# A change to a kernel

A Trainium2 kernel in Tile for eight cores. Each change is traced through the code before it is run; then its result is given, and at the end why.

## The inputs

From the reference program:

~~~python
D_MODEL = 1024
BATCH = 1
SEQ = 256
DEPTH = 2
N_MIXERS = 2
HEAD_DIM = 64
MIX_WIDTH = D_MODEL
MEM_HEADS = 4
MEM_WIDTH = MEM_HEADS * HEAD_DIM
TOK_WIDTH = MIX_WIDTH - MEM_WIDTH
MEM_LEN = 256
S5_GROUP_CH = 16
S5_GROUPS = TOK_WIDTH // S5_GROUP_CH
S5_STATE = 64
DT_MIN = 0.001
DT_MAX = 0.1
MOBA_HEADS = TOK_WIDTH // HEAD_DIM
MOBA_BLOCK = 256
MOBA_TOPK = 3
Q_CHUNK = 32
FFN_HIDDEN = -(-(8 * D_MODEL) // (3 * 256)) * 256
N_S5_LAYERS = (DEPTH + 1) // 2
N_MOBA_LAYERS = DEPTH // 2
RMS_EPS = 1e-6
NEG_INF = -1e30
kernel_name = "hybrid_s5_moba_memory_trunk"
~~~

The reference program's inputs, by name, type and shape, before any split over the cores:

~~~text
x: bfloat16 [1, 256, 1024]
mem: bfloat16 [1, 256, 1024]
mem_norm_g: bfloat16 [1024]
w_mem_kv: bfloat16 [1024, 512]
mix_norm_g: bfloat16 [2, 1024]
s5_w_in: bfloat16 [1, 1024, 1024]
s5_lambda_re: bfloat16 [1, 48, 64]
s5_lambda_im: bfloat16 [1, 48, 64]
s5_log_dt: bfloat16 [1, 48]
s5_b_re: bfloat16 [1, 48, 64, 16]
s5_b_im: bfloat16 [1, 48, 64, 16]
s5_c_re: bfloat16 [1, 48, 16, 64]
s5_c_im: bfloat16 [1, 48, 16, 64]
s5_d: bfloat16 [1, 768]
s5_w_glu: bfloat16 [1, 768, 768]
s5_b_glu: bfloat16 [1, 768]
moba_w_in: bfloat16 [1, 1024, 2560]
w_out: bfloat16 [2, 1024, 1024]
ffn_norm_g: bfloat16 [2, 1024]
w_gate: bfloat16 [2, 1024, 2816]
w_up: bfloat16 [2, 1024, 2816]
w_down: bfloat16 [2, 2816, 1024]
final_norm_g: bfloat16 [1024]
~~~

## The kernel

This version passes the check below. Parts that the changes do not touch are left out, as marked.

~~~python
import numpy as np
import concourse.bass as bass
import concourse.tile as tile
from concourse import mybir
from concourse.masks import make_identity
BF = mybir.dt.bfloat16
F16 = mybir.dt.float16
F32 = mybir.dt.float32
ALU = mybir.AluOpType
ACTF = mybir.ActivationFunctionType
AX = mybir.AxisListType
ET = mybir.EngineType
ALL = ("core_a", "core_b", "hbm")
GROUPS = [list(range(8))]
EPS = 1e-6
MAGIC = 12582912.0
TWO_PI = 6.283185307179586
# ... lines 18 to 23 stand in the diff
        "s5_b_re": (None, ALL, None, None),
        "s5_b_im": (None, ALL, None, None),
        "s5_c_re": (None, ALL, None, None),
        "s5_c_im": (None, ALL, None, None),
        "s5_d": (None, ALL),
        "s5_w_glu": (None, None, ALL),
# ... lines 30 to 57 left out
def kernel(tc, ins, outs):
    nc = tc.nc
    V, A, P, T, S = nc.vector, nc.scalar, nc.gpsimd, nc.tensor, nc.sync
    out = outs[0]
    core_tab = nc.inline_tensor(_core_table(), name="core_tab")
    lane_tab = nc.inline_tensor(_lane_table(), name="lane_tab")
    x = ins["x"][0]
    mem = ins["mem"][0]
    def after(dma, ins_):
        if ins_ is not None:
            tc.add_manual_dep(dma.ins, ins_.ins.name, mybir.DependencyInfo(mybir.DependencyClass.Sync, mybir.DependencyReason.DATA), reason="load pacing")
        return dma
# ... lines 70 to 74 left out
    ):
        def sb(shape, dt, name):
            return sp.tile(shape, dt, name=name)
        def rot(shape, dt, tag, bufs=2):
            return rp.tile(shape, dt, name=tag, tag=tag, bufs=bufs)
        def ps_mm(shape, name, dt=F32):
            return pp.tile(shape, dt, name=name, tag="mm", bufs=4)
        def ps_tp(shape, name, dt=BF):
            return pp.tile(shape, dt, name=name, tag="tp", bufs=3)
        def ps_sm(shape, name, dt=F32):
# ... lines 85 to 97 stand in the diff
        bglu = sb([96, 1], BF, "bglu")
        gfr = sb([4, 256], BF, "gfr")
        win = wp.tile([128, 8, 160], BF, name="win")
        wkv = wp.tile([128, 8, 96], BF, name="wkv")
        wglu = wp.tile([96, 8, 96], BF, name="wglu")
        wo = [wp.tile([128, 8, 128], BF, name=f"wo{l}") for l in range(2)]
        wgu = [wp.tile([128, 8, 2, 352], BF, name=f"wgu{l}") for l in range(2)]
        wd = [wp.tile([128, 3, 1024], BF, name=f"wd{l}") for l in range(2)]
        ctab = wp.tile([128, 202], F32, name="ctab")
# ... lines 107 to 179 stand in the diff
        P.iota(ntab[:, 0:4], [[-1, 4]], base=3, channel_multiplier=0, allow_small_or_imprecise_dtypes=True)
        P.iota(ntab[:, 4:9], [[1, 5]], base=0, channel_multiplier=0, allow_small_or_imprecise_dtypes=True)
        P.iota(ntab[:, 9:73], [[4, 64]], base=0, channel_multiplier=0, allow_small_or_imprecise_dtypes=True)
        gm = wp.tile([128, 2], F32, name="gm")
# ... lines 184 to 188 left out
        mhalf = wp.tile([128, 2], F32, name="mhalf")
# ... lines 190 to 195 left out
        for ri in range(2):
# ... lines 197 to 199 left out
        sel4 = wp.tile([4, 128], BF, name="sel4")
        V.tensor_copy(sel4[:].rearrange("p (b q) -> p b q", b=4), ident[0:4, 0:4].unsqueeze(2).to_broadcast([4, 4, 32]))
        identh = wp.tile([128, 128], F16, name="identh")
        V.tensor_copy(identh[:], ident[:])
        nident = wp.tile([128, 128], F16, name="nident")
        V.tensor_scalar_mul(nident[:], ident[:], -1.0)
        identf = wp.tile([128, 128], F32, name="identf")
# ... lines 207 to 212 stand in the diff
        ag_s = [[sb([128, 8, 1], F32, f"ag_s{l}{h}") for h in range(2)] for l in range(3)]
# ... lines 214 to 220 stand in the diff
        ):
            sem_of = {id(t): s for t, s in zip(recvs, cc_.sems)}
            def gather(dst, src):
                s = sem_of[id(dst)]
                inc = cc_.remote_dma_broadcast_einops(dst[:], src, remote_sem=s, repeat="R p f -> S p R f")
                cc_.wait_inc(s, inc, acquire=[dst[:]])
            def alltoall(dst, src, pat, **kw):
                s = sem_of[id(dst)]
                inc = cc_.remote_dma_broadcast_einops(dst[:], src, remote_sem=s, rearrange=pat, **kw)
                cc_.wait_inc(s, inc, acquire=[dst[:]])
            def rstd_from(ss, r):
# ... lines 232 to 263 stand in the diff
            V.tensor_copy(lam[:].rearrange("p a b -> p (a b)"), rT[:])
            ld = sb([128, 2, 3], F32, "ld")
            V.tensor_tensor(ld[:], lam[:], dt[:].unsqueeze(1).to_broadcast([128, 2, 3]), op=ALU.mult)
            mag = sb([128, 3, 9], F32, "mag")
            V.tensor_tensor(mag[:], ld[:, 0, :].unsqueeze(2).to_broadcast([128, 3, 9]),
                            ntab[:, 0:9].unsqueeze(1).to_broadcast([128, 3, 9]), op=ALU.mult)
            A.activation(mag[:].rearrange("p a b -> p (a b)"), mag[:].rearrange("p a b -> p (a b)"), ACTF.Exp)
# ... lines 271 to 293 stand in the diff
            P.memset(m4[:, :, :, 0:1], 0.0)
            bd = sb([128, 2, 3, 32], BF, "bd")
            P.tensor_tensor(bd[:].rearrange("p r a (g c) -> p (r a) g c", g=2),
                            bc[:].rearrange("p r a c -> p (r a) c").unsqueeze(2).to_broadcast([128, 6, 2, 16]),
                            gm[:].unsqueeze(1).unsqueeze(3).to_broadcast([128, 6, 2, 16]), op=ALU.mult)
# ... lines 299 to 301 left out
            P.tensor_tensor(dsum[:], den[:, 0], den[:, 1], op=ALU.add)
            pw = sb([128, 2, 3, 9], F32, "pw")
            V.tensor_tensor(pw[:], tr[:], mag[:].unsqueeze(1).to_broadcast([128, 2, 3, 9]), op=ALU.mult)
            w1p = {}
            pairs = {"ir": (1, 0), "rr": (0, 0), "ii": (1, 1), "ri": (0, 1)}
# ... lines 307 to 324 stand in the diff
                wps = ps_mm([128, 3, 128], f"w1ps{ri}")
                for q in range(3):
                    T.matmul(wps[:, q], w1p[a][:, q].rearrange("p j c -> p (j c)"), identh[:], start=True, stop=False)
                    T.matmul(wps[:, q], w1p[b][:, q].rearrange("p j c -> p (j c)"), idn[:], start=False, stop=True)
                A.copy(w1[ri][:].rearrange("p a n -> p (a n)"), wps[:].rearrange("p a n -> p (a n)"))
            make_w1(0)
            make_w1(1)
            V.tensor_copy(cc[:, :, 1, :], cc[:, :, 0, :])
# ... lines 333 to 345 stand in the diff
            P.tensor_tensor(fq[:], nm[:], lp[:, 1:2].to_broadcast([128, 2, 3]), op=ALU.mult)
            ff = sb([128, 2, 3], F32, "ff")
            P.tensor_tensor(ff[:, 0], fp[:, 0], fq[:, 1], op=ALU.add)
            P.tensor_tensor(ff[:, 1], fp[:, 1], fq[:, 0], op=ALU.subtract)
            qa = sb([128, 2, 3, 5], F32, "qa")
            qb = sb([128, 2, 3, 5], F32, "qb")
            qn = sb([128, 2, 3, 5], F32, "qn")
            P.tensor_tensor(qa[:], pw[:, :, :, 4:9], ff[:, 0].unsqueeze(1).unsqueeze(3).to_broadcast([128, 2, 3, 5]), op=ALU.mult)
# ... lines 354 to 379 stand in the diff
                            gm[:].unsqueeze(1).unsqueeze(3).to_broadcast([128, 6, 2, 16]), op=ALU.mult)
            cw = {}
            def make_cw(key, eng):
                qr, cr = {"ii": (1, 1), "rr": (0, 0), "ri": (0, 1), "ir": (1, 0)}[key]
                cw[key] = sb([128, 3, 5, 32], F32, "cw_" + key)
                eng.tensor_tensor(cw[key][:], qn[:, qr].unsqueeze(3).to_broadcast([128, 3, 5, 32]),
# ... lines 386 to 417 stand in the diff
            ec = ek[:, 0].unsqueeze(1).to_broadcast([128, 2, 3, 64])
            es = ek[:, 1:3]
            f1 = lambda t: t[:].rearrange("p r a k -> p (r a k)")
# ... lines 421 to 430 left out
            V.tensor_tensor(p1[:, :, :, 1:65], w[:], ec, op=ALU.mult)
            V.tensor_tensor(p2[:, :, :, 1:65], w[:], es, op=ALU.mult)
            for q in range(3):
                for ri in range(2):
                    for j in range(4):
                        T.matmul(tps[32 * j:32 * j + 32, q], bd[:, ri, q, :],
# ... lines 437 to 444 stand in the diff
                ks = slice(32 * h, 32 * h + 32)
                y = ps_mm([128, 128], f"y{h}")
                steps = [dtoe, toe, (0, p1, 0), (1, p1, 1), (1, p2, 0), (0, p2, 1)]
                for i in range(4):
                    for si, st in enumerate(steps):
                        for q in range(3):
                            o = y[32 * q:32 * q + 32, 32 * i:32 * i + 32]
                            if st is dtoe or st is toe:
                                T.matmul(o, st[:, q, 32 * i:32 * i + 32], U[:, q, h, :],
                                         start=(si == 0), stop=False, tile_position=(0, 32 * q))
                            else:
                                wi, src, part = st
                                T.matmul(o, cfa[wi][:, q, 4 + i, :], src[:, part, q, ks],
                                         start=False, stop=(si == 5), tile_position=(0, 32 * q))
                A.activation(y_own[h][:], y[0:96, :], ACTF.Gelu)
# ... lines 460 to 495 stand in the diff
                A.activation(pr[:, 0:nk], s_in, ACTF.Exp, bias=bias, scale=scale, accum_out=rs[:])
                V.reciprocal(rs[:], rs[:])
                V.tensor_scalar_mul(pr[:, 0:nk], pr[:, 0:nk], rs[:])
                return pr
            def flip(pr, nk, tag, ev):
                n = nk // 128
                tp = ps_tp([128, 2, 128], "tp_" + tag, F16)
                for k in range(n):
                    T.transpose(tp[:, k, :], pr[:, 128 * k:128 * k + 128], identh[:])
# ... lines 505 to 521 stand in the diff
                    T.matmul(z[:], wglu[:, k, :], ag_y[h][:, k, :], start=(k == 0), stop=(k == 7))
                th = rot([96, 128], F32, "th")
                A.activation(th[:], z[:], ACTF.Tanh, bias=bh[:], scale=0.5)
                pT = flip(prm0[h], 256, "m", V)
                mo = ps_mm([128, 128], f"mo{h}")
                for k in range(2):
                    T.matmul(mo[96:128, :], vm[:, k, :], pT[:, k, :], start=(k == 0), stop=(k == 1), tile_position=(0, 96))
# ... lines 529 to 535 stand in the diff
                for i, (lhs, rhs) in enumerate(terms):
                    T.matmul(acc[:], lhs, rhs, start=(i == 0), stop=False)
                for k in range(8):
                    T.matmul(acc[:], wo[l][:, k, :], ag_m[l][h][:, k, :], start=False, stop=(k == 7))
                return acc
            def share_x(acc, g, dst, l, h):
                snd = rot([128, 128], F16, "snd", 4)
                d = A.mul(snd[:], acc[:], g)
                gather(dst, snd[:])
                A.copy(hi[l][h][:], acc[:])
                sq = rot([128, 128], BF, "sq")
                V.tensor_tensor(sq[:], hi[l][h][:], hi[l][h][:], op=ALU.mult)
                ssp = ps_sm([128, 1], f"ssp{l}{h}")
                T.matmul(ssp[:], sq[:], ones1[:], start=True, stop=True)
# ... lines 550 to 556 stand in the diff
                ss = rot([128, 1], F32, "ss", 3)
                V.tensor_reduce(ss[:], src[:].rearrange("p r o -> p (r o)"), axis=AX.X, op=ALU.add)
                r = rot([128, 1], F32, "rcol", 3)
                rstd_from(ss[:], r[:])
                return r
            def gate_up(l, h, src, ssrc):
# ... lines 563 to 580 left out
            def hid_T(hid):
                hT = rot([128, 3, 128], F16, "hT")
                tp = ps_tp([128, 2, 128], "tp_hid", F16)
# ... lines 584 to 590 left out
            def down(l, h, hT, extra=None):
                part = rot([128, 1024], F16, "part")
                for c in range(4):
                    dn = ps_mm([128, 256], f"do{l}{h}{c}")
                    for j, (o, n) in enumerate(HT):
                        T.matmul(dn[:], hT[0:n, j], wd[l][0:n, j, 256 * c:256 * c + 256], start=(j == 0), stop=(j == 2 and extra is None))
                    if extra is not None:
                        T.matmul(dn[:], extra, place[:, 2 * c:2 * c + 2].rearrange("p a q -> p (a q)"), start=False, stop=True)
                    if c % 2 == 0:
                        A.copy(part[:, 256 * c:256 * c + 256], dn[:])
                    else:
# ... lines 602 to 638 stand in the diff
                rq = rot([128, 2], F32, "rq")
                V.tensor_scalar_mul(rq[:, 0:1], r[:], -0.125)
                V.tensor_scalar_mul(rq[:, 1:2], r[:], 0.125)
                pj = ps_mm([128, 416], f"pj{h}")
                for k in range(8):
                    T.matmul(pj[:], xk(src, k), wmo[:, k, :], start=(k == 0), stop=(k == 7))
                qk = rot([128, 256], F16, "qk")
                V.tensor_scalar_mul(qk[:, 0:128], pj[:, 0:128], rq[:, 0:1])
# ... lines 647 to 652 stand in the diff
                V.tensor_copy(qT[h][:], tqk[:, 0])
                A.copy(kT[:, 128 * h:128 * h + 128], tqk[:, 1])
                tqm = ps_sm([64, 128], f"tqm{h}")
                T.transpose(tqm[:], qm[:], identf[:])
                qmT = rot([64, 128], F32, "qmT")
                A.copy(qmT[:], tqm[:])
                nk = 128 * (h + 1)
                prs = []
                ss_ = []
                for a in range(2):
# ... lines 663 to 676 stand in the diff
                for a in range(2):
                    for k in range(h + 1):
                        T.matmul(ao[0:96, :], va[a][:, k, :], pts[a][:, k, :], start=(n == 0), stop=(n == 2 * h + 1))
                        n += 1
                pT = flip(prm, 256, "m", V)
                for k in range(2):
# ... lines 683 to 694 stand in the diff
            def last_b(h):
                x3 = ps_mm([128, 256], f"x3_{h}")
                for q in range(4):
                    T.matmul(x3[32 * q:32 * q + 32, :], selb[:], rs_1[h][:, 256 * q:256 * q + 256], start=True, stop=True, tile_position=(0, 32 * q))
                sq = rot([128, 256], BF, "sq3")
# ... lines 700 to 710 left out
                for q in range(4):
                    dst = out[0, 128 * h:128 * h + 128, 256 * q:256 * q + 256].rearrange("(r a j) f -> a j r f", r=2, j=4)
                    (S if q % 2 else A).dma_start(out=dst, in_=ag_o[h][32 * q:32 * q + 16].rearrange("a (j r) f -> a j r f", j=4))
            hid = gate_up(1, 0, ag_x[2][0], ag_s[2][0])
            last_a(0, hid)
            hid = gate_up(1, 1, ag_x[2][1], ag_s[2][1])
# ... lines 717 to 721 stand in the diff
~~~

## The check

Each version is built for the chip and then run in the instruction-level simulator with its race detector on. The run must end, and the outputs must be finite and agree with the reference within bounds. A version can fail by a data race, a semaphore race, a deadlock, NaN or inf, wrong values, a read of memory that it has not written, or a refusal by the build. The simulator fills memory that was never written with NaN and refuses most reads of bytes that still belong to an earlier tile. Tile gives a tile its slot at its first write; tiles of one tag take their slots in the order in which the code first writes them, while other ready work may be reordered; a deadlock over slots is found when the kernel is built.

## Change 1, to the kernel above

~~~diff
--- before.py
+++ after.py
@@ -18,6 +18,7 @@
 HT = ((0, 128), (128, 128), (256, 96))
 def input_shard_spec():
     return {
+        "mem": (None, ALL, None),
         "s5_lambda_re": (None, ALL, None),
         "s5_lambda_im": (None, ALL, None),
         "s5_log_dt": (None, ALL),
@@ -85,13 +86,11 @@
             return pp.tile(shape, dt, name=name, tag="sm", bufs=1)
         def kcols(w, start, n):
             return w.rearrange("(k p) n -> p k n", p=128)[:, :, bass.ds(start, n)]
-        x_sb = sb([128, 2, 1024], BF, "x_sb")
-        m_sb = sb([128, 2, 1024], BF, "m_sb")
+        xm = sb([64, 1024], BF, "xm")
+        xo = sb([128, 2, 128], BF, "xo")
         prow = sb([6, 128], BF, "prow")
         ldt = sb([2, 3], BF, "ldt")
-        grow = sb([16, 128], BF, "grow")
-        mrow = sb([8, 128], BF, "mrow")
-        frow = sb([2, 128], BF, "frow")
+        grow = sb([26, 128], BF, "grow")
         bc = sb([128, 2, 3, 16], BF, "bc")
         cc = sb([96, 2, 2, 64], BF, "cc")
         d_t = sb([32, 3], BF, "d_t")
@@ -107,73 +106,59 @@
         lane = wp.tile([128, 416], F32, name="lane")
         wmo = wp.tile([128, 8, 416], BF, name="wmo")
         gfin = wp.tile([128, 256], F32, name="gfin")
-        def load_x(h):
-            return x[128 * h:128 * h + 128, :].rearrange("(c j) n -> j c n", j=4)
-        S.dma_start(out=x_sb[:, 0, :], in_=load_x(0))
-        S.dma_start(out=ldt[:], in_=ins["s5_log_dt"][0].rearrange("(a b) -> b a", b=2))
-        S.dma_start(out=prow[0:3, :], in_=ins["s5_lambda_re"][0].rearrange("(a b) p -> a (b p)", b=2))
+        S.dma_start(out=xm[32:64, :], in_=mem)
+        A.dma_start(out=ldt[:], in_=ins["s5_log_dt"][0].rearrange("(a b) -> b a", b=2))
+        A.dma_start(out=prow[0:3, :], in_=ins["s5_lambda_re"][0].rearrange("(a b) p -> a (b p)", b=2))
         A.dma_start(out=prow[3:6, :], in_=ins["s5_lambda_im"][0].rearrange("(a b) p -> a (b p)", b=2))
-        A.dma_start(out=grow[:], in_=ins["mix_norm_g"].rearrange("l (k p) -> (l k) p", p=128))
+        A.dma_start(out=grow[0:16, :], in_=ins["mix_norm_g"].rearrange("l (k p) -> (l k) p", p=128))
         pid = nc.sync.partition_id()
+        S.dma_start(out=xm[0:32, :], in_=x.rearrange("(h c j) n -> h j c n", h=2, j=4)[bass.ds(pid // 4, 1), bass.ds(pid % 4, 1)].rearrange("a b c n -> (a b c) n"))
         warm = sb([128, 1], F32, "warm")
         V.memset(warm[:], 0.0)
         A.activation(warm[:], warm[:], ACTF.Exp)
+        A.dma_start(out=grow[16:24, :], in_=ins["mem_norm_g"].rearrange("(k p) -> k p", p=128))
+        A.dma_start(out=grow[24:26, :], in_=ins["ffn_norm_g"][:, :])
         for ri, sfx in enumerate(("re", "im")):
             A.dma_start(out=bc[:, ri], in_=ins["s5_b_" + sfx][0].rearrange("(a b) p c -> (b p) a c", b=2))
         S.dma_start(out=win[:, :, 0:96], in_=kcols(ins["s5_w_in"][0], pid * 96, 96))
-        S.dma_start(out=x_sb[:, 1, :], in_=load_x(1))
         for ri, sfx in enumerate(("re", "im")):
             S.dma_start(out=cc[:, ri, 0, :], in_=ins["s5_c_" + sfx][0].rearrange("g c p -> (g c) p"))
         S.dma_start(out=d_t[:], in_=ins["s5_d"][0].rearrange("(a q) -> q a", a=3))
-        S.dma_start(out=mrow[:], in_=ins["mem_norm_g"].rearrange("(k p) -> k p", p=128))
-        S.dma_start(out=m_sb[:], in_=mem.rearrange("(h p) n -> p h n", p=128))
+        S.dma_start(out=ctab[:], in_=core_tab[bass.ds(pid, 1), :].to_broadcast([128, 202]))
         S.dma_start(out=wkv[:, :, 0:64], in_=kcols(ins["w_mem_kv"], (pid // 2) * 64, 64))
+        S.dma_start(out=win[:, :, 96:160], in_=kcols(ins["s5_w_in"][0], (pid // 2) * 64 + 768, 64))
         S.dma_start(out=wkv[:, :, 64:96], in_=kcols(ins["w_mem_kv"], pid * 32 + 256, 32))
-        S.dma_start(out=win[:, :, 96:160], in_=kcols(ins["s5_w_in"][0], (pid // 2) * 64 + 768, 64))
-        S.dma_start(out=wglu[:], in_=ins["s5_w_glu"][0].rearrange("(k p) n -> p k n", p=96))
         S.dma_start(out=bglu[:], in_=ins["s5_b_glu"].rearrange("o n -> n o"))
-        S.dma_start(out=ctab[:], in_=core_tab[bass.ds(pid, 1), :].to_broadcast([128, 202]))
-        S.dma_start(out=frow[:], in_=ins["ffn_norm_g"][:, :])
-        def load_wo(l, dep=None):
-            after(S.dma_start(out=wo[l][0:96], in_=ins["w_out"][l, 0:768].rearrange("(k p) n -> p k n", p=96)), dep)
-            return after(S.dma_start(out=wo[l][96:128], in_=ins["w_out"][l, 768:1024].rearrange("(k p) n -> p k n", p=32)), dep)
-        def load_gu(l, q, dep=None):
-            i, hf = q // 2, q % 2
-            return after(S.dma_start(out=wgu[l][:, 4 * hf:4 * hf + 4, i, :],
-                                     in_=ins[("w_gate", "w_up")[i]][l].rearrange("(k p) n -> p k n", p=128)[:, 4 * hf:4 * hf + 4, :]), dep)
-        def load_wd(l, j, dep=None):
-            if j:
-                return after(S.dma_start(out=wd[l][0:96, 2, :], in_=ins["w_down"][l, 256:352, :]), dep)
-            return after(S.dma_start(out=wd[l][:, 0:2, :], in_=ins["w_down"][l, 0:256, :].rearrange("(j p) n -> p j n", p=128)), dep)
+        tail = [S.dma_start(out=wglu[:], in_=ins["s5_w_glu"][0].rearrange("(k p) n -> p k n", p=96))]
+        def paced(out_, in_):
+            tail.append(after(S.dma_start(out=out_, in_=in_), tail[-2] if len(tail) > 1 else None))
+        for h in range(2):
+            paced(xo[:, h, :], x[128 * h:128 * h + 128, bass.ds(pid * 128, 128)].rearrange("(c j) n -> j c n", j=4))
+        def load_wo(l):
+            paced(wo[l][0:96, 0:4], ins["w_out"][l, 0:384].rearrange("(k p) n -> p k n", p=96))
+            paced(wo[l][0:96, 4:8], ins["w_out"][l, 384:768].rearrange("(k p) n -> p k n", p=96))
+            paced(wo[l][96:128], ins["w_out"][l, 768:1024].rearrange("(k p) n -> p k n", p=32))
+        def load_gu(l):
+            for i in range(2):
+                for q in range(4):
+                    paced(wgu[l][:, 2 * q:2 * q + 2, i, :], ins[("w_gate", "w_up")[i]][l].rearrange("(k p) n -> p k n", p=128)[:, 2 * q:2 * q + 2, :])
+        def load_wd(l):
+            for j in range(2):
+                paced(wd[l][:, j, :], ins["w_down"][l, 128 * j:128 * j + 128, :])
+            paced(wd[l][0:96, 2, :], ins["w_down"][l, 256:352, :])
         load_wo(0)
-        g0 = load_gu(0, 0)
-        g1 = load_gu(0, 1)
-        g2 = load_gu(0, 2, g0)
-        g3 = load_gu(0, 3, g1)
-        load_wd(0, 0, g2)
-        load_wd(0, 1, g3)
+        paced(lane[:], lane_tab[:, :])
+        paced(gfr[:], ins["final_norm_g"].rearrange("(q n) -> q n", q=4))
+        load_gu(0)
+        load_wd(0)
         mw = ins["moba_w_in"][0]
-        def load_mo(part, dep=None):
-            o, n, st = ((0, 128, (pid + pid // 2) * 64), (128, 128, (pid + pid // 2) * 64 + 768),
-                        (256, 96, pid * 96 + 1536), (352, 64, (pid // 2) * 64 + 2304))[part]
-            after(S.dma_start(out=wmo[:, :, o:o + n], in_=kcols(mw, st, n)), dep)
-        def load_tabs(dep=None):
-            after(S.dma_start(out=lane[:], in_=lane_tab[:, :]), dep)
-            after(S.dma_start(out=gfr[:], in_=ins["final_norm_g"].rearrange("(q n) -> q n", q=4)), dep)
-        later = [
-            lambda d: load_mo(0, d),
-            lambda d: load_mo(1, d),
-            lambda d: (load_mo(2, d), load_mo(3, d)),
-            lambda d: (load_tabs(d), load_wo(1, d)),
-            lambda d: (load_gu(1, 0, d),),
-            lambda d: (load_gu(1, 1, d),),
-            lambda d: (load_gu(1, 2, d),),
-            lambda d: (load_gu(1, 3, d),),
-            lambda d: (load_wd(1, 0, d), load_wd(1, 1, d)),
-        ]
-        def next_load(dep):
-            if later:
-                later.pop(0)(dep)
+        for o, n, st in ((0, 128, (pid + pid // 2) * 64), (128, 128, (pid + pid // 2) * 64 + 768),
+                         (256, 96, pid * 96 + 1536), (352, 64, (pid // 2) * 64 + 2304)):
+            for q in range(2):
+                paced(wmo[:, 4 * q:4 * q + 4, o:o + n], kcols(mw, st, n)[:, 4 * q:4 * q + 4, :])
+        load_wo(1)
+        load_gu(1)
+        load_wd(1)
         ident = wp.tile([128, 128], BF, name="ident")
         make_identity(nc, ident[:])
         ntab = wp.tile([128, 73], F32, name="ntab")
@@ -207,6 +192,7 @@
         V.tensor_copy(identf[:], ident[:])
         rep32 = wp.tile([32, 4, 32], BF, name="rep32")
         V.tensor_copy(rep32[:], ident[0:32, 0:32].unsqueeze(1).to_broadcast([32, 4, 32]))
+        ag_h = [sb([128, 8, 256], F16, f"ag_h{i}") for i in range(2)]
         ag_y = [sb([96, 8, 128], F16, f"ag_y{h}") for h in range(2)]
         ag_m = [[sb([128, 8, 128], F16, f"ag_m{l}{h}") for h in range(2)] for l in range(2)]
         ag_x = [[sb([128, 8, 128], F16, f"ag_x{l}{h}") for h in range(2)] for l in range(3)]
@@ -214,7 +200,7 @@
         rs_0 = [sb([128, 8, 128], F16, f"rs_0{h}") for h in range(2)]
         rs_1 = [sb([128, 1024], F16, f"rs_1{h}") for h in range(2)]
         ag_o = [sb([128, 8, 256], BF, f"ag_o{h}") for h in range(2)]
-        recvs = ag_y + ag_m[0] + ag_m[1] + ag_x[0] + ag_x[1] + ag_x[2] + ag_s[0] + ag_s[1] + ag_s[2] + rs_0 + rs_1 + ag_o
+        recvs = ag_h + ag_y + ag_m[0] + ag_m[1] + ag_x[0] + ag_x[1] + ag_x[2] + ag_s[0] + ag_s[1] + ag_s[2] + rs_0 + rs_1 + ag_o
         with (
             tc.collective(replica_groups=GROUPS, shared_outs=[t[:] for t in recvs], sems=len(recvs)) as cc_,
             tc.manual_schedule(engines={ET.PE, ET.Activation, ET.DVE, ET.Pool}),
@@ -232,32 +218,12 @@
                 t = rot([128, 1], F32, "rstd_t", 4)
                 V.tensor_scalar(t[:], ss, 1.0 / 1024, EPS, ALU.mult, ALU.add)
                 P.tensor_tensor(r, t[:], mhalf[:, 0:1], op=ALU.pow)
-            def transposes(src, nm):
-                tps_ = [ps_tp([128, 4, 128], f"tp_{nm}{i}") for i in range(2)]
-                for k in range(8):
-                    T.transpose(tps_[k // 4][:, k % 4, :], src[:, 128 * k:128 * k + 128], ident[:])
-                return tps_
-            def evict(tp, dst, g, eng, i):
-                ks = slice(4 * i, 4 * i + 4)
-                if eng is A:
-                    for k in range(4):
-                        A.mul(dst[:, 4 * i + k, :], tp[i][:, k, :], g[:, 4 * i + k:4 * i + k + 1])
-                else:
-                    V.tensor_tensor(dst[:, ks, :], tp[i][:], g[:, ks].unsqueeze(2).to_broadcast([128, 4, 128]), op=ALU.mult)
-            rst_x = sb([128, 2], F32, "rst_x")
-            rst_m = sb([128, 2], F32, "rst_m")
-            ss_x = sb([128, 4], F32, "ss_x")
-            def sumsq(src, dst):
-                junk = rot([128, 1024], BF, "sq_junk")
-                A.activation(junk[:], src, ACTF.Square, accum_out=dst)
-            xT = [sb([128, 8, 128], F16, f"xT{h}") for h in range(2)]
             rT = ps_sm([128, 6], "rT", BF)
             dps = ps_mm([128, 3], "dps")
             T.matmul(dps[:], sel2[:], ldt[:], start=True, stop=True)
             T.transpose(rT[:], prow[:], ident[0:6, 0:6])
-            tpx = transposes(x_sb[:, 0, :], "x0")
-            gT = ps_mm([128, 16], "gT", BF)
-            T.transpose(gT[:], grow[:], ident[0:16, 0:16])
+            gT = ps_mm([128, 26], "gT", BF)
+            T.transpose(gT[:], grow[:], ident[0:26, 0:26])
             dt = sb([128, 3], F32, "dt")
             A.activation(dt[:], dps[:], ACTF.Exp)
             lam = sb([128, 2, 3], F32, "lam")
@@ -271,23 +237,34 @@
             thf = sb([128, 3], F32, "thf")
             V.tensor_scalar_mul(thf[:], ld[:, 1, :], 1.0 / TWO_PI)
             f2 = lambda t: t.rearrange("p a b c -> p (a b c)")
-            def phases(n0, n, nm):
+            def phases(n0, n, nm, E):
                 ph = sb([128, 2, 3, n], F32, nm)
                 phr = sb([128, 2, 3, n], F32, nm + "_r")
-                V.tensor_tensor(ph[:, 1], thf[:].unsqueeze(2).to_broadcast([128, 3, n]),
+                E.tensor_tensor(ph[:, 1], thf[:].unsqueeze(2).to_broadcast([128, 3, n]),
                                 ntab[:, n0:n0 + n].unsqueeze(1).to_broadcast([128, 3, n]), op=ALU.mult)
-                V.tensor_scalar_add(ph[:, 0], ph[:, 1], 0.25)
-                V.tensor_scalar(f2(phr[:]), f2(ph[:]), MAGIC, MAGIC, ALU.add, ALU.subtract)
-                V.tensor_tensor(f2(ph[:]), f2(ph[:]), f2(phr[:]), op=ALU.subtract)
+                E.tensor_scalar_add(ph[:, 0], ph[:, 1], 0.25)
+                E.tensor_scalar(f2(phr[:]), f2(ph[:]), MAGIC, MAGIC, ALU.add, ALU.subtract)
+                E.tensor_tensor(f2(ph[:]), f2(ph[:]), f2(phr[:]), op=ALU.subtract)
                 return ph
-            ph = phases(0, 9, "ph")
+            ssx = sb([64, 1], F32, "ssx")
+            junk = sb([64, 1024], BF, "junk")
+            A.activation(junk[:], xm[:], ACTF.Square, accum_out=ssx[:])
+            ph = phases(0, 9, "ph", V)
+            phb = phases(9, 64, "phb", P)
+            sin_warm = sb([128, 1], F32, "sin_warm")
             tr = sb([128, 2, 3, 9], F32, "tr")
             A.activation(f2(tr[:]), f2(ph[:]), ACTF.Sin, scale=TWO_PI)
-            gx = sb([128, 16], F32, "gx")
-            V.tensor_copy(gx[:], gT[:])
-            evict(tpx, xT[0], gx, V, 0)
-            evict(tpx, xT[0], gx, A, 1)
-            sumsq(x_sb[:, 0, :], ss_x[:, 0:1])
+            gx = sb([128, 27], F32, "gx")
+            V.tensor_copy(gx[:, 0:26], gT[:])
+            rxm = sb([64, 1], F32, "rxm")
+            V.tensor_scalar(ssx[:], ssx[:], 1.0 / 1024, EPS, ALU.mult, ALU.add)
+            P.tensor_tensor(rxm[:], ssx[:], mhalf[0:64, 0:1], op=ALU.pow)
+            xn = sb([64, 1024], F16, "xn")
+            V.tensor_scalar_mul(xn[:], xm[:], rxm[:])
+            xT = [sb([128, 8, 32], F16, f"xT{i}") for i in range(2)]
+            tpx = ps_tp([128, 8, 64], "tpx", F16)
+            for k in range(8):
+                T.transpose(tpx[:, k, :], xn[:, 128 * k:128 * k + 128], identh[0:64, 0:64])
             m4 = sb([128, 2, 3, 64], F32, "m4")
             for ri in range(2):
                 P.tensor_copy(m4[:, ri], mag[:, :, 8:9].to_broadcast([128, 3, 64]))
@@ -307,18 +284,22 @@
             def make_w1p(key):
                 ar, br = pairs[key]
                 w1p[key] = sb([128, 3, 4, 32], F16, "w1p_" + key)
-                (P if key == "ir" else V).tensor_tensor(
+                V.tensor_tensor(
                     w1p[key][:], pw[:, ar, :, 0:4].unsqueeze(3).to_broadcast([128, 3, 4, 32]),
                     bd[:, br].unsqueeze(2).to_broadcast([128, 3, 4, 32]), op=ALU.mult)
-            for key in ("ir", "rr", "ii", "ri"):
+            V.tensor_tensor(xT[0][:], tpx[:, :, 0:32], gx[:, 0:8].unsqueeze(2).to_broadcast([128, 8, 32]), op=ALU.mult)
+            gather(ag_h[0], xT[0][:].rearrange("p k c -> p (k c)"))
+            for key in ("rr", "ii", "ri", "ir"):
                 make_w1p(key)
+            for k in range(8):
+                A.mul(xT[1][:, k, :], tpx[:, k, 32:64], gx[:, 16 + k:17 + k])
+            gather(ag_h[1], xT[1][:].rearrange("p k c -> p (k c)"))
             V.reciprocal(dsum[:], dsum[:])
-            u = [None, None]
-            def project(h):
-                u[h] = ps_mm([128, 96], f"u{h}")
-                for k in range(8):
-                    T.matmul(u[h][:], xT[h][:, k, :], win[:, k, 0:96], start=(k == 0), stop=(k == 7))
-            project(0)
+            ek = sb([128, 3, 3, 64], F32, "ek")
+            A.activation(f2(ek[:, 0:2]), f2(phb[:]), ACTF.Sin, scale=TWO_PI)
+            A.activation(ek[:, 2].rearrange("p a n -> p (a n)"), phb[:, 1].rearrange("p a n -> p (a n)"), ACTF.Sin, scale=-TWO_PI)
+            gelu_warm = sb([128, 1], F32, "gelu_warm")
+            A.activation(gelu_warm[:], ek[:, 2, 2, 63:64], ACTF.Gelu)
             w1 = [sb([128, 3, 128], F16, f"w1_{ri}") for ri in range(2)]
             def make_w1(ri):
                 a, b, idn = (("rr", "ii", nident), ("ri", "ir", identh))[ri]
@@ -333,13 +314,29 @@
             cps = ps_tp([128, 2, 96], "cps")
             for ri in range(2):
                 T.transpose(cps[:, ri], cc[:, ri].rearrange("p d q -> p (d q)"), ident[0:96, 0:96])
-            tpx1 = transposes(x_sb[:, 1, :], "x1")
+            dcol_ps = ps_sm([128, 3], "dcol_ps")
+            T.matmul(dcol_ps[:], rep32[:].rearrange("p a b -> p (a b)"), d_t[:], start=True, stop=True)
+            dcol = sb([128, 3], F32, "dcol")
+            A.copy(dcol[:], dcol_ps[:])
+            dtoe = sb([128, 3, 128], BF, "dtoe")
+            for q in range(3):
+                A.mul(dtoe[:, q], ident[:], dcol[:, q:q + 1])
+            def hx(i, k, a, b):
+                return ag_h[i][:, a:b, 32 * k:32 * k + 32]
+            U = sb([128, 3, 2, 32], F16, "U")
+            ups = ps_mm([128, 3, 2, 32], "ups")
+            for q in range(3):
+                for k in range(8):
+                    rhs4 = ag_h[0][:, :, 32 * k:32 * k + 32].rearrange("p (h j) c -> p h j c", h=2)
+                    for j in range(4):
+                        T.matmul(ups[32 * j:32 * j + 32, q], win[:, k, 32 * q:32 * q + 32], rhs4[:, :, j, :],
+                                 start=(k == 0), stop=(k == 7), tile_position=(0, 32 * j))
+            A.copy(U[:].rearrange("p q h c -> p (q h c)"), ups[:].rearrange("p q h c -> p (q h c)"))
             lp = sb([128, 2, 3], F32, "lp")
             nm = sb([128, 2, 3], F32, "nm")
             P.tensor_scalar_add(nm[:, 0], pw[:, 0, :, 5], -1.0)
             P.tensor_copy(nm[:, 1], pw[:, 1, :, 5])
             P.tensor_tensor(lp[:], lam[:], dsum[:].unsqueeze(1).to_broadcast([128, 2, 3]), op=ALU.mult)
-            rstd_from(ss_x[:, 0:1], rst_x[:, 0:1])
             fp = sb([128, 2, 3], F32, "fp")
             fq = sb([128, 2, 3], F32, "fq")
             P.tensor_tensor(fp[:], nm[:], lp[:, 0:1].to_broadcast([128, 2, 3]), op=ALU.mult)
@@ -354,26 +351,6 @@
             P.tensor_tensor(qb[:], pw[:, :, :, 4:9], ff[:, 1].unsqueeze(1).unsqueeze(3).to_broadcast([128, 2, 3, 5]), op=ALU.mult)
             P.tensor_tensor(qn[:, 0], qa[:, 0], qb[:, 1], op=ALU.subtract)
             P.tensor_tensor(qn[:, 1], qa[:, 1], qb[:, 0], op=ALU.add)
-            ek = sb([128, 3, 3, 64], F32, "ek")
-            phb = phases(9, 64, "phb")
-            A.activation(f2(ek[:, 0:2]), f2(phb[:]), ACTF.Sin, scale=TWO_PI)
-            A.activation(ek[:, 2].rearrange("p a n -> p (a n)"), phb[:, 1].rearrange("p a n -> p (a n)"), ACTF.Sin, scale=-TWO_PI)
-            ue = sb([128, 3, 2, 32], F16, "ue")
-            U = sb([128, 3, 2, 32], F16, "U")
-            V.tensor_scalar_mul(ue[:, :, 0, :], u[0][:].rearrange("p (q c) -> p q c", q=3), rst_x[:, 0:1])
-            evict(tpx1, xT[1], gx, V, 0)
-            evict(tpx1, xT[1], gx, V, 1)
-            sumsq(x_sb[:, 1, :], ss_x[:, 1:2])
-            gelu_warm = sb([128, 1], F32, "gelu_warm")
-            A.activation(gelu_warm[:], ek[:, 2, 2, 63:64], ACTF.Gelu)
-            dcol_ps = ps_sm([128, 3], "dcol_ps")
-            T.matmul(dcol_ps[:], rep32[:].rearrange("p a b -> p (a b)"), d_t[:], start=True, stop=True)
-            dcol = sb([128, 3], F32, "dcol")
-            A.copy(dcol[:], dcol_ps[:])
-            dtoe = sb([128, 3, 128], BF, "dtoe")
-            for q in range(3):
-                A.mul(dtoe[:, q], ident[:], dcol[:, q:q + 1])
-            project(1)
             cd = sb([128, 2, 3, 32], BF, "cd")
             V.tensor_tensor(cd[:].rearrange("p r a (g c) -> p (r a) g c", g=2),
                             cps[:].rearrange("p r (a g c) -> p (r a) g c", g=2, a=3),
@@ -386,32 +363,32 @@
                                   cd[:, cr].unsqueeze(2).to_broadcast([128, 3, 5, 32]), op=ALU.mult)
             make_cw("ii", P)
             make_cw("rr", V)
-            rstd_from(ss_x[:, 1:2], rst_x[:, 1:2])
             make_cw("ri", P)
-            make_cw("ir", P)
-            place = sb([128, 8, 128], BF, "place")
-            P.tensor_tensor(place[:], ident[:].unsqueeze(1).to_broadcast([128, 8, 128]), ctab[:, 2:10].unsqueeze(2).to_broadcast([128, 8, 128]), op=ALU.mult)
-            V.tensor_scalar_mul(ue[:, :, 1, :], u[1][:].rearrange("p (q c) -> p q c", q=3), rst_x[:, 1:2])
-            V.transpose(U[:].rearrange("p q h c -> p (q h c)"), ue[:].rearrange("p q h c -> p (q h c)"))
+            make_cw("ir", V)
             v = [ps_mm([128, 2, 3, 64], f"v{sw}") for sw in range(2)]
             for sw in range(2):
                 for ri in range(2):
                     for q in range(3):
                         T.matmul(v[sw][:, ri, q], w1[ri ^ sw][:, q], U[:, q].rearrange("p h c -> p (h c)"), start=True, stop=True)
-            sc8 = sb([128, 2], F32, "sc8")
-            V.tensor_scalar_mul(sc8[:], rst_x[:], 0.125)
             bh = sb([96, 1], F32, "bh")
             V.tensor_scalar_mul(bh[:], bglu[:], 0.5)
-            mT = [sb([128, 8, 128], F16, f"mT{h}") for h in range(2)]
-            gTm = ps_sm([128, 10], "gTm", BF)
-            T.transpose(gTm[:, 0:8], mrow[:], ident[0:8, 0:8])
-            T.transpose(gTm[:, 8:10], frow[:], ident[0:2, 0:2])
-            gm8 = sb([128, 11], F32, "gm8")
-            A.copy(gm8[:, 0:10], gTm[:])
-            tpm0 = transposes(m_sb[:, 0, :], "m0")
-            evict(tpm0, mT[0], gm8, A, 0)
-            evict(tpm0, mT[0], gm8, A, 1)
-            sumsq(m_sb[:, 0, :], ss_x[:, 2:3])
+            qm_ps = ps_mm([64, 256], "qm_ps")
+            for k in range(8):
+                T.matmul(qm_ps[:], win[:, k, 96:160], hx(0, k, 0, 8), start=(k == 0), stop=(k == 7))
+            qm0 = sb([64, 256], F32, "qm0")
+            A.mul(qm0[:], qm_ps[:], 0.125)
+            kvp = ps_mm([96, 256], "kvp")
+            for k in range(8):
+                T.matmul(kvp[:], wkv[:, k, :], hx(1, k, 0, 8), start=(k == 0), stop=(k == 7))
+            km = sb([64, 256], F32, "km")
+            A.copy(km[:], kvp[0:64, :])
+            vT = sb([96, 256], F16, "vT")
+            A.copy(vT[64:96, :], kvp[64:96, :])
+            vps = ps_tp([128, 2, 32], "vps", F16)
+            for t in range(2):
+                T.transpose(vps[:, t], vT[64:96, 128 * t:128 * t + 128], identh[64:96, 64:96])
+            vm = sb([128, 2, 32], F16, "vm")
+            A.copy(vm[:].rearrange("p a n -> p (a n)"), vps[:].rearrange("p a n -> p (a n)"))
             V.tensor_tensor(cfa[0][:, :, 3:8, :], cw["rr"][:], cw["ii"][:], op=ALU.subtract)
             toe = sb([128, 3, 128], F16, "toe")
             tps = ps_tp([128, 3, 128], "tps", F32)
@@ -437,8 +414,6 @@
                                  cfa[ri][:, q, 3 - j:7 - j, :].rearrange("p a c -> p (a c)"),
                                  start=(ri == 0), stop=(ri == 1), tile_position=(0, 32 * j))
             A.copy(toe[:].rearrange("p a n -> p (a n)"), tps[:].rearrange("p a n -> p (a n)"))
-            tpm1 = transposes(m_sb[:, 1, :], "m1")
-            sumsq(m_sb[:, 1, :], ss_x[:, 3:4])
             y_own = [sb([96, 128], F16, f"y_own{h}") for h in range(2)]
             yh = [sb([96, 128], F16, f"yh{h}") for h in range(2)]
             def emit_y(h):
@@ -460,36 +435,10 @@
                 gather(ag_y[h], y_own[h][:])
             emit_y(0)
             emit_y(1)
-            j8 = sb([128, 8], F32, "j8")
-            V.tensor_tensor_reduce(j8[:], gx[:, 8:16], ctab[:, 2:10], 1.0, 0.0, ALU.mult, ALU.add, gm8[:, 10:11])
-            km = sb([64, 256], F32, "km")
-            vm = sb([128, 2, 32], F16, "vm")
-            qm0 = sb([64, 256], F32, "qm0")
-            kv = [None, None]
-            evict(tpm1, mT[1], gm8, V, 0)
-            evict(tpm1, mT[1], gm8, V, 1)
-            for h in range(2):
-                rstd_from(ss_x[:, 2 + h:3 + h], rst_m[:, h:h + 1])
-                P.tensor_scalar_mul(yh[h][:], y_own[h][:], 0.5)
             exp_warm = sb([96, 1], F32, "exp_warm")
             A.activation(exp_warm[:], y_own[1][:, 0:1], ACTF.Exp, scale=0.0)
-            qm_ps = ps_mm([64, 256], "qm_ps")
-            for h in range(2):
-                for k in range(8):
-                    T.matmul(qm_ps[:, 128 * h:128 * h + 128], win[:, k, 96:160], xT[h][:, k, :], start=(k == 0), stop=(k == 7))
-            A.copy(qm0[:], qm_ps[:])
-            def mem_kv(h):
-                kv[h] = ps_mm([128, 96], f"kv{h}")
-                for k in range(8):
-                    T.matmul(kv[h][:], mT[h][:, k, :], wkv[:, k, :], start=(k == 0), stop=(k == 7))
-                kt = rot([128, 64], F32, "kt")
-                V.tensor_scalar_mul(kt[:], kv[h][:, 0:64], rst_m[:, h:h + 1])
-                ktp = ps_mm([64, 128], f"ktp{h}")
-                T.transpose(ktp[:], kt[:], identf[:])
-                V.tensor_copy(km[:, 128 * h:128 * h + 128], ktp[:])
-                V.tensor_scalar_mul(vm[:, h, :], kv[h][:, 64:96], rst_m[:, h:h + 1])
-            mem_kv(0)
-            mem_kv(1)
+            place = sb([128, 8, 128], BF, "place")
+            P.tensor_tensor(place[:], ident[:].unsqueeze(1).to_broadcast([128, 8, 128]), ctab[:, 2:10].unsqueeze(2).to_broadcast([128, 8, 128]), op=ALU.mult)
             def softmax_T(s_in, nk, bias, scale, tag, ev):
                 pr = rot([128, 256], F16, "pr_" + tag)
                 rs = rot([128, 1], F32, "rs_" + tag)
@@ -505,17 +454,31 @@
                 pT = rot([128, 2, 128], F16, "pT_" + tag)
                 (A.copy if ev is A else ev.tensor_copy)(pT[:, 0:n].rearrange("p a q -> p (a q)"), tp[:, 0:n].rearrange("p a q -> p (a q)"))
                 return pT
-            def mem_softmax(qm, tag, scale=None):
+            def mem_scores(qm, tag):
                 s = ps_mm([128, 256], "ms_" + tag)
                 for i in range(2):
                     T.matmul(s[:, 128 * i:128 * i + 128], qm, km[:, 128 * i:128 * i + 128], start=True, stop=True)
+                return s
+            def mem_softmax(s):
                 nmax = rot([128, 1], F32, "mmax")
                 V.reduce_max(nmax[:], s[:], axis=AX.X, negate=True)
-                if scale is not None:
-                    V.tensor_tensor(nmax[:], nmax[:], scale, op=ALU.mult)
-                return softmax_T(s[:], 256, nmax[:], 1.0 if scale is None else scale, "m", V)
+                return softmax_T(s[:], 256, nmax[:], 1.0, "m", V)
             mix = [[sb([128, 128], F16, f"mix{l}{h}") for h in range(2)] for l in range(2)]
-            prm0 = [mem_softmax(qm0[:, 128 * h:128 * h + 128], f"l0{h}", sc8[:, h:h + 1]) for h in range(2)]
+            prm0 = [mem_softmax(mem_scores(qm0[:, 128 * h:128 * h + 128], f"l0{h}")) for h in range(2)]
+            for h in range(2):
+                V.tensor_scalar_mul(yh[h][:], y_own[h][:], 0.5)
+            j8 = sb([128, 8], F32, "j8")
+            V.tensor_tensor_reduce(j8[:], gx[:, 8:16], ctab[:, 2:10], 1.0, 0.0, ALU.mult, ALU.add, gx[:, 26:27])
+            alibi = []
+            for a in range(2):
+                it = sb([128, 256], F32, f"alibi{a}")
+                V.tensor_scalar_mul(it[:], lane[:, 160:416], ctab[:, a:a + 1])
+                alibi.append(it)
+            selb = sb([128, 32], F16, "selb")
+            V.tensor_copy(selb[:], lane[:, 0:32])
+            gps = ps_mm([128, 256], "gps")
+            T.matmul(gps[:], sel4[:], gfr[:], start=True, stop=True)
+            V.tensor_copy(gfin[:], gps[:])
             for h in range(2):
                 z = ps_mm([96, 128], f"z{h}")
                 for k in range(8):
@@ -529,7 +492,6 @@
                 A.copy(mix[0][h][96:128, :], mo[96:128, :])
                 d = V.scalar_tensor_tensor(mix[0][h][0:96, :], th[:], 1.0, yh[h][:], ALU.add, ALU.mult)
                 gather(ag_m[0][h], mix[0][h][:])
-                next_load(d)
             hi = [[sb([128, 128], F16, f"hi{l}{h}") for h in range(2)] for l in range(3)]
             def out_proj(l, h, terms):
                 acc = ps_mm([128, 128], f"x1_{l}{h}")
@@ -550,7 +512,6 @@
                 ssc = rot([128, 1], F32, "ssc", 4)
                 V.tensor_copy(ssc[:], ssp[:])
                 gather(ag_s[l][h], ssc[:])
-                next_load(d)
             def xk(src, k):
                 return src[:, k, :]
             def norm_of(src):
@@ -602,37 +563,25 @@
                         d = V.tensor_copy(part[:, 256 * c:256 * c + 256], dn[:])
                 return part, d
             for h in range(2):
-                share_x(out_proj(0, h, [(x_sb[:, h, 128 * k:128 * k + 128], place[:, k, :]) for k in range(8)]), gm8[:, 8:9], ag_x[0][h], 0, h)
+                share_x(out_proj(0, h, [(xo[:, h, :], ident[:])]), gx[:, 24:25], ag_x[0][h], 0, h)
             def ffn0_a(h):
                 hid = gate_up(0, h, ag_x[0][h], ag_s[0][h])
                 part, d = down(0, h, hid_T(hid))
                 alltoall(rs_0[h], part[:].rearrange("p (r f) -> p r f", r=8), "R p S f -> S p R f")
-                next_load(d)
             def ffn0_b(h):
                 acc = ps_mm([128, 128], f"x2_{h}")
                 T.matmul(acc[:], identh[:], hi[0][h][:], start=True, stop=False)
                 for k in range(8):
                     T.matmul(acc[:], rs_0[h][:, k, :], identh[:], start=False, stop=(k == 7))
-                share_x(acc, gm8[:, 10:11], ag_x[1][h], 1, h)
+                share_x(acc, gx[:, 26:27], ag_x[1][h], 1, h)
             ffn0_a(0)
             hid1 = gate_up(0, 1, ag_x[0][1], ag_s[0][1])
             ffn0_b(0)
             part, d = down(0, 1, hid_T(hid1))
             alltoall(rs_0[1], part[:].rearrange("p (r f) -> p r f", r=8), "R p S f -> S p R f")
-            next_load(d)
-            alibi = []
-            for a in range(2):
-                it = sb([128, 256], F32, f"alibi{a}")
-                V.tensor_scalar_mul(it[:], lane[:, 160:416], ctab[:, a:a + 1])
-                alibi.append(it)
-            selb = sb([128, 32], F16, "selb")
-            V.tensor_copy(selb[:], lane[:, 0:32])
             qT = [sb([128, 128], F16, f"qT{h}") for h in range(2)]
             kT = sb([128, 256], F16, "kT")
             va = [sb([128, 2, 96], F16, f"va{a}") for a in range(2)]
-            gps = ps_mm([128, 256], "gps")
-            T.matmul(gps[:], sel4[:], gfr[:], start=True, stop=True)
-            V.tensor_copy(gfin[:], gps[:])
             def attend(h):
                 src = ag_x[1][h]
                 r = norm_of(ag_s[1][h])
@@ -647,6 +596,8 @@
                 A.mul(qk[:, 128:256], pj[:, 128:256], r[:])
                 qm = rot([128, 64], F32, "qm")
                 A.mul(qm[:], pj[:, 352:416], rq[:, 1:2])
+                for a in range(2):
+                    V.scalar_tensor_tensor(va[a][:, h, :], pj[:, 256:352], r[:], ctab[:, 10 + 96 * a:106 + 96 * a], ALU.mult, ALU.mult)
                 tqk = ps_tp([128, 2, 128], f"tqk{h}", F16)
                 T.transpose(tqk[:, 0], qk[:, 0:128], identh[:])
                 T.transpose(tqk[:, 1], qk[:, 128:256], identh[:])
@@ -663,14 +614,15 @@
                     s = ps_mm([128, 256], f"s{h}{a}")
                     T.matmul(s[:, 0:nk], qT[h][64 * a:64 * a + 64, :], kT[64 * a:64 * a + 64, 0:nk], start=True, stop=True)
                     ss_.append(s)
+                sm = mem_scores(qmT[:], f"l1{h}")
+                if h == 0:
+                    ffn0_b(1)
                 for a in range(2):
                     sbs = rot([128, 256], F32, "sbs")
                     mn = rot([128, 1], F32, "mn")
                     V.tensor_tensor_reduce(sbs[:, 0:nk], ss_[a][:, 0:nk], alibi[a][:, 256 - nk:256], 1.0, 3e38, ALU.add, ALU.min, mn[:])
                     prs.append(softmax_T(sbs[:, 0:nk], nk, mn[:], -1.0, f"h{a}", V))
-                for a in range(2):
-                    V.scalar_tensor_tensor(va[a][:, h, :], pj[:, 256:352], r[:], ctab[:, 10 + 96 * a:106 + 96 * a], ALU.mult, ALU.mult)
-                prm = mem_softmax(qmT[:], f"l1{h}")
+                prm = mem_softmax(sm)
                 pts = [flip(prs[a], nk, f"h{a}", V if a else A) for a in range(2)]
                 ao = ps_mm([128, 128], f"ao{h}")
                 n = 0
@@ -683,12 +635,10 @@
                     T.matmul(ao[96:128, :], vm[:, k, :], pT[:, k, :], start=(k == 0), stop=(k == 1), tile_position=(0, 96))
                 d = V.tensor_copy(mix[1][h][:], ao[:])
                 gather(ag_m[1][h], mix[1][h][:])
-                next_load(d)
             attend(0)
-            ffn0_b(1)
             attend(1)
             for h in range(2):
-                share_x(out_proj(1, h, [(identh[:], hi[1][h][:])]), gm8[:, 9:10], ag_x[2][h], 2, h)
+                share_x(out_proj(1, h, [(identh[:], hi[1][h][:])]), gx[:, 25:26], ag_x[2][h], 2, h)
             def last_a(h, hid):
                 part, _ = down(1, h, hid_T(hid), hi[2][h][:])
                 alltoall(rs_1[h], part[:], "R (S a) f -> S (R a) f", sizes={"a": 16})
@@ -717,5 +667,3 @@
             last_b(0)
             last_a(1, hid)
             last_b(1)
-            while later:
-                next_load(None)
~~~

### Trace

**1. Hunks in order.**
- `mem` becomes sharded on its row axis: 256 rows over 8 cores, 32 each.
- Tiles: `x_sb`, `m_sb`, `mrow`, `frow` go; `xm [64,1024]`, `xo [128,2,128]`, `grow [26,128]` come.
- Loads: `xm` in two parts, new `grow` rows, weights in smaller pieces paced by `tail[-2]`; `next_load` goes.
- `ag_h` (2 × [128,8,256] F16) joins `recvs`.
- `transposes`, `evict`, `sumsq`, `xT[128,8,128]` go; one Square, `rxm`, `xn`, `tpx`, two small `xT` and two gathers come. `phases` takes an engine; `phb` runs on Pool.
- `w1p` "ir" goes to V; `ek` and `gelu_warm` move earlier.
- `ups` writes U directly; `dcol`/`dtoe` move earlier; cw "ir" goes to V.
- `qm_ps`, `kvp`, `vT`, `vps` replace the memory path; `yh`, `alibi`, `selb`, `gps`, `place` move.
- `gm8` columns become `gx` columns; the residual term uses `xo`; `ffn0_b(1)` moves inside `attend(0)`; `va` moves up.

**2. Which rows does each core load?** The source is `x.rearrange("(h c j) n -> h j c n", h=2, j=4)` at `pid // 4`, `pid % 4`. Core 0 has h=0, j=0: rows 0, 4, …, 124. Core 5 has h=1, j=1: rows 129, 133, …, 253. Core 7: 131, …, 255. Each has 32 rows, matching `xm[0:32]`. Folding `(a b c)` over two unit dims loses no address; the builder's handling of that fold is not printed. `mem` is 32 rows into `xm[32:64]`. Both halves are written before Square reads `xm[:]`.

**3. Gains.** `grow` rows 0–15, 16–23 and 24–25 are all loaded, so the 26-row transpose reads no gap. `gT` is [128,26] BF, 52 bytes, an even count. `gx[:, 0:26]` takes it. Old `gm8` 8, 9, 10 become 24, 25, 26. Column 26 is filled by `V.tensor_tensor_reduce(... gx[:, 26:27])` before `ffn0_b` reads it. Layer 0 uses `gx[:, 0:8]`, memory `gx[:, 16 + k:17 + k]`. The indices agree.

**4. Norm chain, and can V and Pool block each other?** V: `ph`, `gx`, `ssx`, then `xn`, which needs `rxm` from Pool. Pool: `phb` (needs `thf`, earlier on V), then `rxm` (needs `ssx`, earlier on V). Every wait points backwards in code order. Pool then makes `m4`, `bd` and `dsum` without anything later from V. `sin_warm` is created but never written or read, so no unwritten byte is read through it.

Pool touches only SBUF in `phases`: `thf`, `ntab`, `ph`, `phr`. The Trainium skill bars Pool from PSUM, and none of these is there. Its 16-partition cores read only their own partitions, so no cross-core staleness arises.

**5. Transposes.** `tpx` is [128,8,64] F16, 1024 bytes, one bank. `xn` chunk [64,128] with `identh[0:64, 0:64]` gives [128,64]. V reads columns 0–31, ACT 32–63, of the same bank: is this a bank collision? The skill page on PSUM says reads by two engines of one bank and quadrant collide, but one tile accessed by two engines is serialised by the scheduling layer's bank tracking. The collision question closes on `tpx` being one tile.

**6. First gather and U.** `ag_h[0][:, R, 32k + c]`, with R = 4h + j. In `ups`, `rhs4` has shape [128,2,4,32]; `rhs4[:, :, j, :]` is [128,2,32] and the output `ups[32j:32j+32, q]` is [32,2,32].

First trip q=0, k=0, j=0: start on quadrant 0. j=1..3 start on quadrants 1..3. Middle trip k=4 accumulates. k=7 stops. Does q=1's start harm q=0? It clears only written-bits of that bank and quadrant, and q=0 is complete there; data stays. Last trip q=2, k=7, j=3 stops in quadrant 3. All 128 × 192 elements get written.

Old U held partition 32j + channel, column (q, h, c), made by a 32×32 block transpose of `ue`. New U has the same layout, already normalised by `rxm`. The values agree.

**7. Memory path.** `qm_ps` [64,256] accumulates 8 k-steps from `hx(0, k, 0, 8)`, [128,8,32]: 256 moving columns, under 512. Column 32R + c = 128h + 32j + c, the token order the old `xT[h]` had. The output is two-dimensional while the moving operand has two free dims; counts agree (256), and whether the builder compares shapes is not printed. The `xo` loads likewise put a three-dimensional source into a two-dimensional destination, but that is a DMA, so it does not settle matmul.

Scale: old scores used 0.125·rstd on q and rstd on k. Now rstd is in `xn` and 0.125 in `A.mul(qm0...)`; the bias is −max and scale 1. Equal.

`kvp` rows 0–63 are keys, 64–95 values. `vT[64:96]` is written before its transpose reads it; `identh[64:96, 64:96]` is an identity block on the same partitions; `vps[:, t]` is [128,32]. Rows 0–63 of `vT` are never read. `km` and `vm` index keys in the same rank order.

**8. PSUM slots.** "mm" has 4: dps, gT, w1ps0, w1ps1, ups, v0, v1, qm_ps, kvp, y0, y1. The ninth, kvp, takes a slot freed by ups, which `A.copy(U...)` released; y0 can take qm_ps, released by `A.mul(qm0...)`. No reader of those stands behind the waiting writer. "tp" has 3: tpx, cps, vps, tps; the fourth can take tpx, read long before. "sm" has 1: rT (V copy), then dcol_ps (ACT copy), each read before the next write.

**9. `ffn0_b(1)` inside `attend(0)`.** Tiles: pj, s0, s1, sm, then x2_1 as fifth. Is pj free? Its readers are `qk`, `qm` and the moved `va` lines, all before `tqk`. Had `va` stayed after the softmaxes, V's order would have held pj behind `share_x`; the move removes that. Live peak is s0, s1, sm, x2_1: four. `ssp` uses the sm slot after `A.copy(qmT[:], tqm[:])`. `ao` then takes a freed slot.

Its data, `rs_0[1]`, is sent by `alltoall(rs_0[1], ...)` before `attend(0)`; `attend(1)` reads `ag_x[1][1]`, gathered inside `attend(0)`. Every core runs the same order, so no cross-core cycle.

**10. Loads.** `tail[-2]` always names an older DMA: the first `xo` load gets None, the second waits on `wglu`, the third on the first. Destinations do not overlap, and no compute touches them before their load, so no load waits on compute. Pieces: `wo` 0:4, 4:8, 96:128; `wgu` 2q:2q+2 for q = 0..3; `wd` j=0, 1 and 96 rows; `wmo` halves. All ranges are covered. `lane` and `gfr` are loaded before `alibi`, `selb` and `gps` read them.

**11. Residual.** `xo[:, h, :]` transposed through `ident` gives this core's 128 features, in order (j c). The old sum over `place` selected the same block. `place` is still written before `down`'s extra term. Per partition, removals (16 KiB in `x_sb`, `m_sb`, old `xT`, `mT`, counted at 4 KiB each) exceed additions of about 15.5 KiB, and the rotating `sq_junk` also goes.

**12. Weighing.** No access lacks a writer, no slot cycle appears, and layouts and scales match. The riskiest new access is the `ups` accumulation across quadrants with interleaved groups; `start=(k == 0)` within sequential q, on separate quadrants by the output `ups[32j:32j+32, q]`, closes it. What remains is builder acceptance of the unit-dim fold, `pid % 4` and the matmul shapes. The forecast is a pass, with a build refusal as the main alternative.

Verdict before the run: it passes the check (chance of passing: 77 in 100).

### Result

The version passed the check.

## Why change 1 passed

A near version deadlocked:

~~~text
concourse.bass_interp.DeadlockException: Deadlock detected!
Tile x2_1_1107 (needed by I-1108, InstMatmult from kernel.py::573) is waiting for a slot of tag 'mm' of pool 'ps' (bufs=4); all of that tag's slots are held by ms_l10_1104, pj0_1077, s00_1100, s01_1102.
If the tiles on a line above must be live at the same time, raise bufs= for their tag or give some of them another tag.
Core 0, ins I-1109, InstMatmult from kernel.py::575 deadlocked waiting for instruction I-1108, InstMatmult from kernel.py::573 to start in instruction I-1109
Core 0, ins I-1110, InstMatmult from kernel.py::575 deadlocked waiting for instruction I-1109, InstMatmult from kernel.py::575 to start in instruction I-1110
[cut]
~~~

From that version to this one:

~~~diff
--- before.py
+++ after.py
@@ -597,4 +597,6 @@
                 qm = rot([128, 64], F32, "qm")
                 A.mul(qm[:], pj[:, 352:416], rq[:, 1:2])
+                for a in range(2):
+                    V.scalar_tensor_tensor(va[a][:, h, :], pj[:, 256:352], r[:], ctab[:, 10 + 96 * a:106 + 96 * a], ALU.mult, ALU.mult)
                 tqk = ps_tp([128, 2, 128], f"tqk{h}", F16)
                 T.transpose(tqk[:, 0], qk[:, 0:128], identh[:])
@@ -621,6 +623,4 @@
                     V.tensor_tensor_reduce(sbs[:, 0:nk], ss_[a][:, 0:nk], alibi[a][:, 256 - nk:256], 1.0, 3e38, ALU.add, ALU.min, mn[:])
                     prs.append(softmax_T(sbs[:, 0:nk], nk, mn[:], -1.0, f"h{a}", V))
-                for a in range(2):
-                    V.scalar_tensor_tensor(va[a][:, h, :], pj[:, 256:352], r[:], ctab[:, 10 + 96 * a:106 + 96 * a], ALU.mult, ALU.mult)
                 prm = mem_softmax(sm)
                 pts = [flip(prs[a], nk, f"h{a}", V if a else A) for a in range(2)]
~~~

The place where this could most easily have broken is the PSUM tag "mm" with `bufs=4` inside `attend(0)`. There `ffn0_b(1)` now runs after `pj`, both `s` tiles and `sm` have been written, so its accumulator `x2_1` is the fifth tile and needs one of the four slots back.

In the passing version the two `va` lines stand before `tqk`. All readers of `pj` (`qk` twice, `qm`, `va` twice) are therefore issued before `ffn0_b(1)`, and `pj`'s slot comes free for `x2_1`.

The near version kept `V.scalar_tensor_tensor(va[a][:, h, :], pj[:, 256:352], ...)` after the softmaxes. The message shows `x2_1_1107` waiting while `ms_l10_1104`, `pj0_1077`, `s00_1100` and `s01_1102` hold every slot. The readers that would free the other three, `V.tensor_tensor_reduce(sbs...)` and `V.reduce_max(nmax[:], s[:]...)`, also come later on V; the Exp in `softmax_T`, which reads `sm` too, needs that `reduce_max` first. Ahead of them on V stands `share_x`'s `V.tensor_tensor(sq[:], hi[l][h][:], ...)`, which needs `A.copy(hi[l][h][:], acc[:])`, whose `acc` is `x2_1`. That V queue link is read from the code; the printed part of the message names the slot holders and the waiting matmuls, and nothing on V. The deciding rule, that a tile waits for a slot of its tag at its first write, comes from the check's text and the message.

On a chip. No chip run of this version is shown, and a pass in the simulator leaves that open.

The trace in hindsight. Step 9 decided it: it counted the fifth tile, listed `pj`'s readers and named the move of `va` as what frees the slot, as the near run bears out.

The byte count in step 11 is false: "additions of about 15.5 KiB" leaves out `vT`, 512 bytes. With `xm` 2048, `xo` 512, `ag_h` 8192, `junk` 2048, `xn` 2048 and `xT` 1024 the sum is 16384 bytes, so the 16 KiB removed does not exceed it. The two-buffer `sq_junk`, 4096 bytes, gives the margin.

The pass settles that the builder accepts the unit-dim fold, `pid % 4` and the matmul shapes. In step 4, `dsum` rests on left-out lines for `den`. Step 12 names `ups` as the riskiest access, though the slot count was nearer to failing.

To carry over. When a block that allocates a tile is moved into the middle of another that already holds all slots of the same tag, check that every reader of at least one held tile is issued before the moved block, on each in-order engine both use.
